# A change to a kernel

A Trainium2 kernel in raw Bass. Each change is traced through the code before it is run; then its result is given, and at the end why.

## The inputs

From the reference program:

~~~python
D_MODEL = 1024
BATCH = 1
SEQ = 512
DEPTH = 1
DEC_BATCH = 8
DEC_SEQ = 16
PAST_LEN = 512
CHUNK = 64
Q_BLOCK = 128
HEAD_DIM = 64
A_HEADS = 8
A_KV_HEADS = 2
A_REP = A_HEADS // A_KV_HEADS
IDX_HEADS = 4
IDX_DIM = 64
TOPK_MAX = 256
B_HEADS = 8
N_BRANCH = 2
ROPE_THETA = 10000.0
N_EXPERTS = 16
N_GROUPS = 4
EXP_PER_GROUP = N_EXPERTS // N_GROUPS
TOP_K = 2
D_EXPERT = 512
RMS_EPS = 1e-6
A_WIDTH = A_HEADS * HEAD_DIM
B_WIDTH = B_HEADS * HEAD_DIM
IN_SIZES = (A_WIDTH, A_KV_HEADS * HEAD_DIM, A_KV_HEADS * HEAD_DIM, IDX_HEADS * IDX_DIM, IDX_DIM,
            IDX_HEADS, B_WIDTH, B_WIDTH, B_WIDTH, N_BRANCH * D_MODEL)
N_IN = sum(IN_SIZES)
kernel_name = "hybrid_dsa_stickbreak_moe_stream_step"
_drawn_inputs = setup_inputs
def setup_inputs(seed: int = 0) -> dict:
    key = jax.random.key(seed)
    ks = jax.random.split(key, 24)
    def nrm(k, shape, scale):
        return jax.random.normal(k, shape, jnp.float32) * scale
    return {
        "x_prompt": nrm(ks[0], (BATCH, SEQ, D_MODEL), 1.0),
        "x_sample": nrm(ks[1], (DEC_BATCH, DEC_SEQ, D_MODEL), 1.0),
        "cache_a_k": nrm(ks[2], (DEPTH, DEC_BATCH, PAST_LEN, A_KV_HEADS, HEAD_DIM), 1.0),
        "cache_a_v": nrm(ks[3], (DEPTH, DEC_BATCH, PAST_LEN, A_KV_HEADS, HEAD_DIM), 1.0),
        "cache_idx_k": nrm(ks[4], (DEPTH, DEC_BATCH, PAST_LEN, IDX_DIM), 1.0),
        "cache_b_k": nrm(ks[5], (DEPTH, DEC_BATCH, PAST_LEN, B_HEADS, HEAD_DIM), 1.0),
        "cache_b_v": nrm(ks[6], (DEPTH, DEC_BATCH, PAST_LEN, B_HEADS, HEAD_DIM), 1.0),
        "c_prompt": nrm(ks[7], (BATCH, D_MODEL), 1.0),
        "c_sample": nrm(ks[8], (DEC_BATCH, D_MODEL), 1.0),
        "norm1_g": 1.0 + nrm(ks[9], (DEPTH, D_MODEL), 0.02),
        "norm2_g": 1.0 + nrm(ks[10], (DEPTH, D_MODEL), 0.02),
        "w_ada": nrm(ks[11], (DEPTH, D_MODEL, 6 * D_MODEL), 0.5 * D_MODEL ** -0.5),
        "b_ada": nrm(ks[12], (DEPTH, 6 * D_MODEL), 0.01),
        "w_in": nrm(ks[13], (DEPTH, D_MODEL, N_IN), D_MODEL ** -0.5),
        "qn_g": 1.0 + nrm(ks[14], (DEPTH, HEAD_DIM), 0.02),
        "kn_g": 1.0 + nrm(ks[15], (DEPTH, HEAD_DIM), 0.02),
        "w_branch_a": nrm(ks[16], (DEPTH, A_WIDTH, D_MODEL), A_WIDTH ** -0.5),
        "w_branch_b": nrm(ks[17], (DEPTH, B_WIDTH, D_MODEL), B_WIDTH ** -0.5),
        "w_out": nrm(ks[18], (DEPTH, D_MODEL, D_MODEL), D_MODEL ** -0.5),
        "w_router": nrm(ks[19], (D_MODEL, N_EXPERTS), D_MODEL ** -0.5),
        "b_router": nrm(ks[20], (N_EXPERTS,), 0.01),
        "w_exp_gate": nrm(ks[21], (DEPTH, N_EXPERTS, D_MODEL, D_EXPERT), D_MODEL ** -0.5),
        "w_exp_up": nrm(ks[22], (DEPTH, N_EXPERTS, D_MODEL, D_EXPERT), D_MODEL ** -0.5),
        "w_exp_down": nrm(ks[23], (DEPTH, N_EXPERTS, D_EXPERT, D_MODEL), D_EXPERT ** -0.5),
    }
def setup_inputs(seed=0):
    import zlib
    import numpy as np
    out = dict(_drawn_inputs(seed))
    spreads = {}
    factors = {'norm1_g': 2.948, 'qn_g': 8.0, 'kn_g': 3.014}
    for name, (base, spread) in spreads.items():
        noise = np.random.default_rng([zlib.crc32(name.encode()), seed]).standard_normal(out[name].shape)
        drawn = base * np.exp(spread * noise) if base else spread * noise
        out[name] = __import__('jax').numpy.asarray(drawn.astype(out[name].dtype))
    for name, factor in factors.items():
        out[name] = (out[name] * factor).astype(out[name].dtype)
    return out
~~~

## The kernel

This version passes the check below. Parts that the changes do not touch are left out, as marked.

~~~python
from contextlib import ExitStack
import numpy as np
import concourse.bass as bass
from concourse import mybir
F32 = mybir.dt.float32
BF16 = mybir.dt.bfloat16
I32 = mybir.dt.int32
U32 = mybir.dt.uint32
ALU = mybir.AluOpType
ACT = mybir.ActivationFunctionType
X = mybir.AxisListType.X
P = 128
D = 1024
KD = D // P
SEQ = 512
DEC_B, DEC_S, PAST = 8, 16, 512
NT = SEQ // P + DEC_B * DEC_S // P
TOK = NT * P
SMP = NT - 1
HD = 64
# ... lines 21 to 24 left out
NE, NG, EPG = 16, 4, 4
# ... lines 26 to 35 left out
OUT_OF_REACH = -3.0e38
# ... lines 37 to 44 stand in the diff
SLAB = 4096
# ... lines 46 to 51 left out
O_OA = O_VA + 640
# ... lines 53 to 59 stand in the diff
O_ST = O_MB + 960
O_TMP = O_ST + 180
N_TMP = 9830
MEM = O_TMP + N_TMP
def host_constants():
    i = np.arange(P)
    ident = np.eye(P, dtype=np.float32)
    neg_tri = -(i[:, None] >= i[None, :]).astype(np.float32)
    neg_ones = -np.ones((P, P), np.float32)
    own = (i[:, None] // DEC_S) == (i[None, :] // DEC_S)
    own_batch = np.where(own, 0.0, OUT_OF_REACH).astype(np.float32)
# ... lines 71 to 89 stand in the diff
    cb[:, 256:384] = np.where((i[None, :] // CHUNK) <= (i[:, None] // CHUNK), 0.0, -BIG)
# ... lines 91 to 107 left out
def build(nc, a, o, scratch):
    ctx = ExitStack()
    with ctx:
        def sem(name):
            return ctx.enter_context(nc.semaphore(name))
        mem = ctx.enter_context(nc.sbuf_tensor("mem", [P, MEM], F32))
        ps = ctx.enter_context(nc.psum_tensor("ps", [P, 8 * 512], F32))
        def view(at, n, pat=None, **dims):
            v = mem[:, at:at + n]
            return v if pat is None else v.rearrange(pat, **dims)
        def bview(at, n, pat=None, **dims):
# ... lines 119 to 144 left out
        ident = view(O_CF, 128)
# ... lines 146 to 151 left out
        eps = view(O_CF + 544 + UNITS, 1)
# ... lines 153 to 162 stand in the diff
        before_b = bview(O_CB + 192, 128)
        ones_b = bview(O_CB + 256, 128)
        pick_b = bview(O_CB + 320, 1024, "p (b n) -> p b n", b=DEC_B)
# ... lines 166 to 169 left out
        st = O_ST
# ... lines 171 to 234 left out
        rt = O_TMP + 4096
# ... lines 236 to 260 left out
        in_job_w = view(O_TMP + 7168 + 5 * P + 15 * UNITS, 10 * UNITS, "p (c j) -> p c j", j=UNITS)
# ... lines 262 to 294 stand in the diff
            return ps[:, 512 * i:512 * i + n]
        xp = a["x_prompt"].rearrange("b s d -> (b s) d")
# ... lines 297 to 304 stand in the diff
        def out_rows(name, t):
# ... lines 306 to 309 left out
        def slab_moves(s, n):
# ... lines 311 to 329 left out
            if s[0] in ("ak", "av"):
                v = f.rearrange("p (b c n) -> p b c n", b=DEC_B, c=4)
                src = a["cache_a_k" if s[0] == "ak" else "cache_a_v"][0].rearrange("b (c p) h d -> b p c (h d)", p=P)
# ... lines 333 to 459 left out
        def result(eng, key):
            eng.wait_ge(full[place[key][0]], nfull[key])
            return bank(place[key][0])
        def was_read(eng, key):
            eng.wait_ge(free[place[key][0]], place[key][1] + 1)
# ... lines 465 to 474 stand in the diff
        ro_st = (ro_st0, ro_st1)
        act_did, dve_did, pool_did = sem("act_did"), sem("dve_did"), sem("pool_did")
        (rows_zero, m9_first, modT_ready, hT_act, hT_dve) = (
            sem(n) for n in "rows_zero m9_first modT_ready hT_act hT_dve".split())
        (s9_ready, s9T_ready, m9_raw, m9_ready, h_sums, h_ready, sq_ready, ss10_ready,
         rms10_ready, ro_ready, qibd_ready, relu_used, kbt_ready, vb_ready, mask_ready) = (
            sem(n) for n in "s9_ready s9T_ready m9_raw m9_ready h_sums h_ready sq_ready ss10_ready "
                            "rms10_ready ro_ready qibd_ready relu_used "
                            " kbt_ready vb_ready mask_ready".split())
        (qabd_ready, nmax_ready, exp_ready, prob_ready, pT_act, pT_dve, av_done) = (
            sem(n) for n in " qabd_ready nmax_ready exp_ready prob_ready pT_act pT_dve av_done".split())
        (qbbd_ready, z_full, l_ready, sp_ready, cum_full, att_ready, kcT_act, kcT_dve, bv_done, ob_ready, ob_full,
         zq_full, zq_ready) = (
            sem(n) for n in "qbbd_ready z_full l_ready sp_ready cum_full att_ready kcT_act kcT_dve bv_done ob_ready "
                            "ob_full zq_full zq_ready".split())
        (sg_ready, gb_ready, merged, merge_read, x1_ready, sum2_ready, h2_ready, h2T_ready, e_in, e_out,
         sel_ready, jobs_ready, slots_ready, wo_done) = (
# ... lines 492 to 499 stand in the diff
        gx_ld = [sem(f"gate_half_loaded{g}") for g in range(2)]
# ... lines 501 to 513 stand in the diff
                self.eng, self.s, self.n = eng, s, 0
# ... lines 515 to 517 left out
            def settle(self):
                self.eng.wait_ge(self.s, self.n)
        def two_banks(sl):
            return ps[:, 512 * sl:512 * sl + 1024].rearrange("p (g n) -> p g n", g=2)
        def bcast(v, shape, axis):
            return v.unsqueeze(axis).broadcast_to(shape)
# ... lines 524 to 541 left out
        def _(sp):
# ... lines 543 to 545 left out
            for n, s in enumerate(slabs):
                if n >= NSLAB:
                    sp.wait_ge(slab_used, n - NSLAB + 1)
                for dst, src in slab_moves(s, n):
                    sp.dma_start(dst, src).then_inc(slab_ld[n % NSLAB], 16)
                if s == ("b", XB - 1):
                    sp.wait_ge(av_done, NA)
                    for w, n_ in enumerate(("cache_b_k", "cache_b_v")):
                        sp.dma_start(xb[w], a[n_][0, XB].rearrange("(c p) h d -> p c (h d)", p=P)).then_inc(xb_ld, 16)
                if n == NSLAB + 1:
                    sp.dma_start(view(O_CB, NCB // 2), a["const_b"]).then_inc(cb_ld, 16)
                if s == ("brb",):
                    sp.wait_ge(bv_done, NB)
                    sp.wait_ge(rows_st, 160)
                    for g in range(2):
# ... lines 561 to 567 stand in the diff
                expert_part(0, w)
            expert_part(1, 0)
            sp.wait_ge(wo_done, 1)
# ... lines 571 to 573 left out
            sp.wait_ge(e_in, 1)
            expert_part(2, 1)
# ... lines 576 to 589 stand in the diff
            g = nc.gpsimd
            for n_, at in (("b_ada", 0), ("norm1_g", 48), ("norm2_g", 56)):
                row = a[n_].rearrange("a (r n) -> (a r) n", n=P)
                pool.dma_start(rows_t[at:at + row.shape[0]], row).then_inc(rows_ld, 16)
            pool.wait_ge(rows_zero, 1)
            for i, n_ in enumerate(("qn_g", "kn_g")):
                pool.dma_start(rows_t[64 + i:65 + i, 0:HD], a[n_]).then_inc(rows_ld, 16)
            pool.wait_ge(slab_ld[1], 16)
            pool.dma_start(rot, a["rotary"]).then_inc(rot_ld, 16)
            def second_scale(i):
# ... lines 600 to 603 left out
                g.tensor_tensor(m, m, g9[:, i - 8, :], ALU.mult).then_inc(m9_ready, 1)
            g.memset(zeros, 0.0).then_inc(zeros_ready, 1)
            for t in range(NT):
# ... lines 607 to 613 stand in the diff
                pool.dma_start(out_rows("av", t), va[:, t, :]).then_inc(rows_st, 16)
# ... lines 615 to 619 left out
            for j in range(4):
                pool.dma_start(dst[j], m9[32 * j:32 * j + NCOND, 0:4, :]).then_inc(mod_st, 16)
# ... lines 622 to 636 left out
            for i in range(16):
# ... lines 638 to 642 left out
                g.tensor_tensor(mergedT[:, m, 320 * h:320 * h + 320], gb[i % 2][0], gb[i % 2][1],
                                ALU.add).then_inc(merged, 1)
# ... lines 645 to 651 stand in the diff
            for t in range(NT):
                pool.wait_ge(h2_ready, 2 * t + 2)
                pool.dma_start(h2d[P * t:P * t + P, :], h2[t % 2]).then_inc(h2_st[t % 2], 16)
            for t in range(NT):
                pool.dma_start(yd[P * t:P * t + P, :], x1[:, t, :]).then_inc(x1_st, 16)
            pool.wait_ge(slots_ready, 1)
            pool.wait_ge(h2_st[0], 48)
            pool.wait_ge(h2_st[1], 32)
# ... lines 660 to 707 stand in the diff
            pool.wait_ge(kb_st[0], 48)
            pool.wait_ge(kb_st[1], 32)
        @block.scalar
        def _(act):
# ... lines 712 to 779 left out
            for m in range(4):
                for h in range(2):
                    r = result(act, ("qb", m, h))
                    read(("qb", m, h), s.activation(qbT[:, m, 320 * h:320 * h + 320], r[:, 0:320], ACT.Copy,
                                                    scale=HD ** -0.5))
# ... lines 785 to 789 left out
            for j in range(4):
                r = result(act, ("idxT", j))
# ... lines 792 to 798 stand in the diff
# ... lines 799 to 926 left out
            for t in range(NT + 1):
# ... lines 928 to 944 left out
                if t < NT:
# ... lines 946 to 948 left out
                    s.activation(rstd2[:, t:t + 1], ssum2[:, t:t + 1], ACT.Sqrt, scale=1.0 / D, bias=eps).then_inc(sum2_ready, 1)
# ... lines 950 to 952 left out
            act.wait_ge(entries_ready, 1)
            s.activation(at_pos, at_pos_b, ACT.Copy).then_inc(at_pos_ready, 1)
            act.wait_ge(unit_w_ready, 1)
# ... lines 956 to 976 stand in the diff
            v = nc.vector
            def step(ins):
                own(ins)
                own.settle()
# ... lines 981 to 1005 left out
            for half in range(2):
# ... lines 1007 to 1020 left out
                wide = [P, 4, DEC_B, DEC_S]
# ... lines 1022 to 1029 left out
            for t in range(NT):
                x_ = tok[:, t, 0:960].rearrange("p (h d) -> p h d", d=HD)
# ... lines 1032 to 1053 left out
            for h in range(IH):
                for par in range(2):
                    src = featT[HD * (h % 2):HD * (h % 2) + HD, 5 + h // 2, SEQ:TOK].rearrange(
# ... lines 1057 to 1123 left out
            def sample_query(n):
# ... lines 1125 to 1128 left out
                if n < 8:
                    dst = qa_bd[hs, :, HD * h + DEC_S * k:HD * h + DEC_S * k + DEC_S]
                    src = featT[hs, k, SEQ:TOK]
                else:
                    dst, src = qb_bd[hs, :, k, DEC_S * h:DEC_S * h + DEC_S], qbT[hs, k, SEQ:TOK]
# ... lines 1134 to 1291 left out
            lg, aff, bi, ing, bm, oh1, oh2, pr, sb, t1, t2 = (R3[k] for k in "lg aff bi ing bm oh1 oh2 pr sb t1 t2".split())
# ... lines 1293 to 1297 left out
            dve.wait_ge(e_out, 100)
# ... lines 1299 to 1307 stand in the diff
            own(v.tensor_tensor(R4["s"], b4[:, :, :, 2], b4[:, :, :, 3], ALU.min))
# ... lines 1309 to 1337 left out
            dve.wait_ge(h2_st[0], 48)
# ... lines 1339 to 1356 stand in the diff
            for i, oh in enumerate((oh1, oh2)):
                step(v.tensor_tensor(t2, sb, oh, ALU.mult))
                step(v.tensor_reduce(slotf[:, :, i], t2, X, ALU.add))
            entries, wide = slotf.rearrange("p t i -> p (t i)"), [P, 2 * NT, UNITS]
# ... lines 1361 to 1364 left out
            for i in range(2):
                own(v.tensor_tensor(in_job[:, :, i, :], in_job[:, :, 2, :], bcast(entry_part[i], wide, 2), ALU.mult))
# ... lines 1367 to 1385 stand in the diff
                own(v.tensor_tensor(ew[:, :, i], aw[i], rden, ALU.mult))
            own.settle()
# ... lines 1388 to 1400 stand in the diff
            v.tensor_copy(unit_w[:, 0:UNITS], r[:, 0:UNITS]).then_inc(unit_w_ready, 1)
# ... lines 1402 to 1425 stand in the diff
            def slab_wait(s):
# ... lines 1427 to 1433 left out
            def turn4(dst, blocks):
                for k, b in enumerate(blocks):
                    last = tr(dst[:, P * k:P * k + P], b, ident)
                return last
# ... lines 1438 to 1444 left out
            def ada(i, used=1):
                n = slab_wait(("ada", i))
                b = may_fill(("ada", i))
                for k in range(KD + 1):
                    for j in range(4):
                        w, x_ = ((s9T[:, k, :], slab_k[n][:, k, P * j:P * j + P]) if k < KD else
# ... lines 1451 to 1885 left out
            pe.wait_ge(jobs_ready, 1)
            def hold(sm, val):
# ... lines 1888 to 1936 stand in the diff
def _out_shapes():
    p, s = (1, 1, SEQ), (1, DEC_B, DEC_S)
# ... lines 1939 to 1942 left out
def kernel(**inputs):
    import concourse.bacc as bacc
    from concourse.bass_utils import run_bass_kernel_spmd
# ... lines 1946 to 1951 stand in the diff
        a[name] = nc.dram_tensor(f"in_{name}", arr.shape, mybir.dt.from_np(arr.dtype), kind="ExternalInput").ap()
    shapes = _out_shapes()
# ... lines 1954 to 1960 stand in the diff
    return (y[0:SEQ].reshape(1, SEQ, D), y[SEQ:TOK].reshape(DEC_B, DEC_S, D)) + \
        tuple(r.results[0][f"out_{i}"] for i in range(2, len(shapes)))
~~~

## The check

Each version is built for the chip and then run in the instruction-level simulator with its race detector on. The run must end, and the outputs must be finite and agree with the reference within bounds. A version can fail by a data race, a semaphore race, a deadlock, NaN or inf, wrong values, a read of memory that it has not written, or a refusal by the build. The simulator fills memory that was never written with NaN and refuses most reads of bytes that still belong to an earlier tile. The race detector takes semaphore waits and drains, with what follows from them, as order. Queue order serves between TensorE's matmuls and transposes, except in the row-tile case below; on another engine it does not order a compute instruction's write after an earlier compute instruction's read, whatever the distance. It also counts as data races, when nothing orders them, two engines on one PSUM bank and 32-partition quadrant, reads included; two matmuls from different row tiles of one tiling mode into one bank and quadrant; and two Pool instructions in which different Q7 cores both read or both write the same 16 partitions, the cores being counted from each operand's start partition. A wait on an engine's compute instruction covers its earlier compute instructions. Most reads of SBUF or PSUM bytes last written under another tensor's name are refused, padding included.

## Change 1, to the kernel above

~~~diff
--- before.py
+++ after.py
@@ -37,8 +37,13 @@
 TAKEN = -3.39e38
 TAKEN_BELOW = -3.2e38
 COL = dict(qa=0, kvq=512, kiwi=1024, qb=1092, kb=1604, vb=2116, gl=2628)
-UNIT = 64
-UNITS = NE + 2 * TOK // UNIT
+UNIT = 32
+NQ = P // UNIT
+UNITS = 2 * NE + 36
+PAIRS = UNITS // 2
+MOST = TOK // UNIT
+QUART = D // NQ
+ORDER = [EPG * (e % NG) + e // NG for e in range(NE)]
 HALF = D // 2
 NCOND = 1 + DEC_B
 EXP_LN_SET = 6
@@ -53,7 +58,7 @@
 O_OB = O_OA + 2560
 O_H = O_OB + 2560
 O_CF = O_H + 5120
-NCF = 5 * 128 + 16 + 16 + 2 * UNITS + 4 * NT + 4 + 16
+NCF = 5 * 128 + 16 + 16 + UNITS + 4 * NT + MOST + 4 + 16
 O_CB = O_CF + NCF
 NCB = 5 * 128 + 2 * 8 * 128
 O_MB = O_CB + NCB // 2
@@ -71,19 +76,21 @@
     cf = np.zeros((P, NCF), np.float32)
     cf[:, 0:512] = np.concatenate([ident, neg_tri, neg_ones, own_batch], 1)
     cf[:, 512:528] = np.arange(16)
-    cf[:, 528:544] = np.arange(16) // EPG
+    cf[:, 528:544] = np.arange(16) % NG
     cf[:, 544:544 + UNITS] = np.arange(UNITS)
     cf[:, 544 + UNITS] = EPS
     c = 545 + UNITS
     token = np.repeat(np.arange(TOK).reshape(NT, P).T, 2, axis=1)
-    cf[:, c:c + 2 * NT] = 128 * (token // 64)
-    cf[:, c + 2 * NT:c + 4 * NT] = 2 * (token % 64)
+    cf[:, c:c + 2 * NT] = 64 * NQ * (token // 64)
+    cf[:, c + 2 * NT:c + 4 * NT] = NQ * (token % 64)
     c += 4 * NT
-    cf[:, c:c + UNITS] = UNIT * (1 + np.arange(UNITS))
-    cf[:, c + UNITS] = 2 * (TOK + i % UNIT)
-    cf[:, c + UNITS + 1:c + UNITS + 1 + P] = np.arange(P) % UNIT
-    cf[:, c + UNITS + 1 + P] = i // UNIT
-    cf[:, c + UNITS + 2 + P:c + UNITS + 18 + P] = (i[:, None] % 32) == np.arange(16)
+    cf[:, c:c + MOST] = UNIT * (1 + np.arange(MOST))
+    c += MOST
+    for j in range(2):
+        cf[:, c + j] = NQ * (TOK + UNIT * j + i % UNIT)
+    cf[:, c + 2:c + 2 + P] = np.arange(P) % UNIT
+    cf[:, c + 2 + P] = i // UNIT
+    cf[:, c + 3 + P:c + 19 + P] = (i[:, None] % 32) == np.arange(16)
     cb = np.zeros((P, NCB), np.float32)
     cb[:, 0:128] = ident
     cb[:, 128:256] = np.where(i[:, None] < i[None, :], 0.0, -BIG)
@@ -153,10 +160,13 @@
         at = O_CF + 545 + UNITS
         entry_part = [view(at + 2 * NT * i, 2 * NT) for i in range(2)]
         at += 4 * NT
-        job_end, spare_row = view(at, UNITS), view(at + UNITS, 1)
-        iota_p = view(at + UNITS + 1, P)
-        row_half = view(at + UNITS + 1 + P, 1)
-        sum_groups = view(at + UNITS + 2 + P, 16)
+        job_end = view(at, MOST)
+        at += MOST
+        spare_row = [view(at + j, 1) for j in range(2)]
+        iota_p = view(at + 2, P)
+        row_quart = view(at + 2 + P, 1)
+        sum_groups = view(at + 3 + P, 16)
+        assert at + 19 + P == O_CB
         ident_b = bview(O_CB, 128)
         later_b = bview(O_CB + 64, 128)
         chunk_b = bview(O_CB + 128, 128)
@@ -262,33 +272,35 @@
         assert 7168 + 5 * P + 25 * UNITS <= N_TMP
         dest, slot_token = view(O_TMP + 1280, UNITS), view(O_TMP + 1280 + UNITS, UNITS)
         cond_f, cond_i = view(O_TMP + 1280 + 2 * UNITS, UNITS), view(O_TMP + 1280 + 3 * UNITS, UNITS).bitcast(I32)
-        g2_rows = view(O_TMP + 2048, HALF)
-        yw = view(O_TMP + 2688, HALF)
-        cond_row = view(O_TMP + 2048 + HALF, UNITS + TOK // UNIT + 2).bitcast(U32)
-        idx_g2 = view(O_TMP + 2048 + HALF + UNITS + TOK // UNIT + 2, 1).bitcast(U32)
+        assert 4 * UNITS <= 320
+        g2_rows = [view(O_TMP + 2048 + QUART * j, QUART) for j in range(2)]
+        tb = O_TMP + 2560
+        ids = view(tb, 6 * (PAIRS + 3), "p (r k j) -> p r k j", k=3, j=2).bitcast(U32)
+        tb += 6 * (PAIRS + 3)
+        idx_out = [view(tb + 2 * j, 2).bitcast(U32) for j in range(2)]
+        idx_in = [view(tb + 4 + j, 1).bitcast(U32) for j in range(2)]
+        unit_n, unit_0, pairs = view(tb + 6, NE).bitcast(I32), view(tb + 22, NE).bitcast(I32), view(tb + 38, 1).bitcast(I32)
+        unit_w = view(tb + 39, UNITS + MOST)
+        odd_i, odd_f, pairs_f = view(tb + 39 + UNITS + MOST, 1).bitcast(I32), view(tb + 40 + UNITS + MOST, 1), view(tb + 41 + UNITS + MOST, 1)
+        assert tb + 42 + UNITS + MOST <= O_TMP + 4096
         cnt = view(rt + 80, 16); nt = view(rt + 96, 16)
         ends = [view(rt + 128 + 16 * i, 16) for i in range(2)]; base = view(rt + 160, 16)
         brb = view(st, 16)
         sel_b = bview(rt + 290, 80, "p (t e) -> p t e", t=NT)
-        found = view(rt + 330, 2 * NT * UNITS, "p (c j) -> p c j", j=UNITS)
-        over = view(rt + 330, NE * 9, "p (e k) -> p e k", k=9)
-        assert rt + 330 + 2 * NT * UNITS <= O_TMP + 7168
-        ids = view(st, 2 * (UNITS + TOK // UNIT + 2), "p (j a) -> p j a", a=2).bitcast(U32)
-        unit_n = view(st + 96, NE).bitcast(I32)
-        unit_0 = view(st + 112, NE).bitcast(I32)
-        idx_in, idx_out = (view(st + 128 + i, 1).bitcast(U32) for i in range(2))
-        unit_w = view(st + 130, UNITS + TOK // UNIT)
-        assert 130 + UNITS + TOK // UNIT <= 180
+        over = view(rt + 330, NE * (MOST - 2), "p (e k) -> p e k", k=MOST - 2)
+        assert rt + 330 + NE * (MOST - 2) <= O_TMP + 7168
         mw_at = [SLAB * (slab_no[("bra",)] % NSLAB), SLAB * (slab_no[("brb",)] % NSLAB), O_QB, O_QB + SLAB,
                  SLAB * (slab_no[("wo", 0)] % NSLAB), SLAB * (slab_no[("wo", 1)] % NSLAB), O_F, O_QB + 2 * SLAB, O_TMP + N_TMP - SLAB]
         assert O_QB + 3 * SLAB <= 33792 and rt + 330 <= O_TMP + N_TMP - SLAB
         mw = [view(i, SLAB) for i in mw_at]
-        hx = view(O_TMP, HALF)
-        hxT = view(O_TMP + 512, HALF, "p (c r) -> p c r", r=P)
-        sil = [view(O_TMP + 1024 + 128 * i, 128) for i in range(2)]
-        hid = [view(O_TMP + 1280 + 128 * i, 128) for i in range(2)]
-        hidT = [view(O_TMP + 1536 + 128 * i, 128) for i in range(2)]
-        yj = view(33792, HALF)
+        hx = [view(O_TMP + QUART * j, QUART) for j in range(2)]
+        hx_any = view(O_TMP, 2 * QUART)
+        hx_turn = view(O_TMP + 512, QUART)
+        hxT = view(O_TMP + 768, QUART, "p (c r) -> p c r", r=P)
+        sil, hid = view(O_TMP + 1024, P), view(O_TMP + 1152, P)
+        hidT = view(O_TMP + 1600, P)
+        yj = [view(33792 + QUART * j, QUART) for j in range(2)]
+        yj_any, g2_any = view(33792, 2 * QUART), view(O_TMP + 2048, 2 * QUART)
         ysum = [view(1024 * t, 1024) for t in range(NT)]
         zeros = view(O_TMP + 8470, 1024)
         def bank(i, n=512):
@@ -297,8 +309,8 @@
         xs = a["x_sample"].rearrange("b s d -> (b s) d")
         w_in, w_ada = a["w_in"][0], a["w_ada"][0]
         modd, h2d, yd = scratch
-        h2_halves, y_halves = (r.rearrange("r (h n) -> (r h) n", h=2) for r in (h2d, yd))
-        mod_halves = modd.rearrange("c (h n) -> (c h) n", n=HALF)
+        h2_quarts, y_quarts = (r.rearrange("r (h n) -> (r h) n", h=NQ) for r in (h2d, yd))
+        mod_quarts = modd.rearrange("c (h n) -> (c h) n", n=QUART)
         rows2 = {n: (o[i].rearrange("l b s h d -> (l b s) (h d)"), o[j].rearrange("l b s h d -> (l b s) (h d)"))
                  for n, i, j in (("ak", 2, 7), ("av", 3, 8), ("bk", 5, 10), ("bv", 6, 11))}
         rows2["ix"] = (o[4].rearrange("l b s d -> (l b s) d"), o[9].rearrange("l b s d -> (l b s) d"))
@@ -465,10 +477,10 @@
         def read(key, ins):
             ins.then_inc(free[place[key][0]], 1)
         (c_ld, cb_ld, c9_ld, rows_ld, m9_st0, m9_st1, rot_ld, rows_st, kb_st0, kb_st1, bc2_ld,
-         x1_ld,  h2_st0, h2_st1, g2_ld, entries_ready,
+         x1_ld,  h2_st0, h2_st1, entries_ready,
          ro_st0, ro_st1) = (
             sem(n) for n in "c_ld cb_ld c9_ld rows_ld m9_st0 m9_st1 rot_ld rows_st kb_st0 kb_st1 bc2_ld "
-                            "x1_ld h2_st0 h2_st1 g2_ld entries_ready "
+                            "x1_ld h2_st0 h2_st1 entries_ready "
                             "ro_st0 ro_st1".split())
         m9_st, kb_st, h2_st = ((m9_st0, m9_st1), (kb_st0, kb_st1),
                                       (h2_st0, h2_st1))
@@ -492,8 +504,7 @@
             sem(n) for n in "sg_ready gb_ready merged merge_read x1_ready sum2_ready h2_ready h2T_ready e_in "
                             "e_out sel_ready jobs_ready slots_ready wo_done".split())
         later_ready = sem("later_ready")
-        yw_ready, yw_free = sem("yw_ready"), sem("yw_free")
-        mod_st, x1_st, idx_g2_ready, cond_ready = sem("mod_st"), sem("x1_st"), sem("idx_g2_ready"), sem("cond_ready")
+        mod_st, x1_st, idx_ready, cond_ready = sem("mod_st"), sem("x1_st"), sem("idx_ready"), sem("cond_ready")
         lgs_ready = sem("lgs_ready")
         weights_ready, at_pos_ready, unit_w_ready = (sem(n) for n in "weights_ready at_pos_ready unit_w_ready".split())
         xb_ld = sem("xb_ld")
@@ -501,13 +512,13 @@
         w_ld = [sem(f"expert_part_loaded{i}") for i in range(9)]
         gate_used, up_used, down_used = sem("gate_used"), sem("up_used"), sem("down_used")
         wr_ld, tables_zero = sem("wr_ld"), sem("tables_zero")
-        idx_in_ready, idx_out_ready, hx_ld, x_full, hxT_ready = (
-            sem(n) for n in "idx_in_ready idx_out_ready hx_ld x_full hxT_ready".split())
+        hx_ld, g2_ld, y_st = ([sem(f"{n}{j}") for j in range(2)] for n in ("rows_loaded", "scale_loaded", "rows_added"))
+        x_in, hx_ready, x_full, hxT_ready = (sem(n) for n in "x_in hx_ready x_full hxT_ready".split())
         gate_full, up_full, sil_done, hid_done, hT_full, hidT_done = (
-            [sem(f"{n}{i}") for i in range(2)] for n in "gate_full up_full sil_done hid_done hT_full hidT_done".split())
-        down_full, yj_ready, y_st = (sem(n) for n in "down_full yj_ready y_st".split())
-        held = {e: sem(f"held_{e}") for e in ("act", "dve", "pe", "pool")}
-        zeros_ready, zeros_st, y_all = sem("zeros_ready"), sem("zeros_st"), sem("y_all")
+            sem(n) for n in "gate_full up_full sil_done hid_done hT_full hidT_done".split())
+        down_full, y_go, yj_ready = (sem(n) for n in "down_full y_go yj_ready".split())
+        held = {e: sem(f"held_{e}") for e in ("act", "dve", "pe", "pool", "sp")}
+        zeros_ready = sem("zeros_ready")
         tile_ld = [sem(f"tile_loaded{t}") for t in range(NT)]
         class Own:
             def __init__(self, eng, s):
@@ -561,7 +572,7 @@
                         sp.dma_start(gx[g], by_k(w_in, COL["gl"] + D * g + 512, 512)).then_inc(gx_ld[g], 16)
             def expert_part(e, w):
                 k = 3 * (e % 3) + w
-                src = a[("w_exp_gate", "w_exp_up", "w_exp_down")[w]][0, e].rearrange("(k p) n -> p k n", p=P)
+                src = a[("w_exp_gate", "w_exp_up", "w_exp_down")[w]][0, ORDER[e]].rearrange("(k p) n -> p k n", p=P)
                 sp.dma_start(mw[k].rearrange("p (k n) -> p k n", k=4 if w == 2 else KD), src).then_inc(w_ld[k], 16)
             sp.wait_ge(merge_read, 1)
             for w in range(3):
@@ -576,14 +587,21 @@
             sp.wait_ge(slots_ready, 1)
             sp.wait_ge(h2_st[0], 48)
             sp.wait_ge(h2_st[1], 32)
-            sp.wait_ge(hx_ld, 16)
+            sp.wait_ge(hx_ld[0], 16)
             sp.wait_ge(unit_w_ready, 1)
             expert_part(2, 2)
             for e in range(3, NE):
                 for w, part_used in enumerate((gate_used, up_used, down_used)):
                     sp.wait_ge(part_used, e - 2)
                     expert_part(e, w)
-            sp.wait_ge(y_all, 1)
+            def hold(sm, val):
+                sp.wait_ge(sm, val)
+                sp.sem_inc(held["sp"], 1)
+            n = nc.sync.value_load(pairs[0:1, 0:1], min_val=1, max_val=PAIRS)
+            for j in range(2):
+                hold(y_st[j], n * 16 + 16)
+                hold(hx_ld[j], n * 16 + 48 - 16 * j)
+                hold(g2_ld[j], n * 16 + 16)
         @block.gpsimd
         def _(pool):
             own = Own(pool, pool_did)
@@ -607,7 +625,7 @@
                 pool.wait_ge(ro_ready, t + 1)
                 if t == 0:
                     pool.wait_ge(zeros_ready, 1)
-                    pool.dma_start(yd[TOK:TOK + UNIT, :], zeros[0:UNIT]).then_inc(zeros_st, 16)
+                    pool.dma_start(yd[TOK:TOK + 2 * UNIT, :], zeros[0:2 * UNIT]).then_inc(y_st[1], 16)
                 rs_ = ro[t % 2]
                 pool.dma_start(out_rows("ak", t), rs_[:, 512:640]).then_inc(ro_st[t % 2], 16)
                 pool.dma_start(out_rows("ix", t), rs_[:, 896:960]).then_inc(ro_st[t % 2], 16)
@@ -645,7 +663,7 @@
             pool.wait_ge(merge_read, 1)
             pool.dma_start(x1[:, 0:SMP, :], xp.rearrange("(t p) n -> p t n", p=P)).then_inc(x1_ld, 16)
             pool.dma_start(x1[:, SMP, :], xs).then_inc(x1_ld, 16)
-            pool.dma_start(brb, a["b_router"].unsqueeze(0).broadcast_to([P, NE])).then_inc(y_st, 16)
+            pool.dma_start(brb, a["b_router"].unsqueeze(0).broadcast_to([P, NE])).then_inc(y_st[0], 16)
             own(g.memset(wr, 0.0))
             own.settle()
             pool.dma_start(wr[:, :, 0:NE], a["w_router"].rearrange("(k p) n -> p k n", k=KD)).then_inc(wr_ld, 16)
@@ -660,48 +678,50 @@
             def hold(sm, v):
                 pool.wait_ge(sm, v)
                 pool.sem_inc(held["pool"], 1)
-            def gather(u, n):
-                g.tensor_copy(idx_in, ids[:, u, 0:1].rearrange("p j a -> p (j a)")).then_inc(idx_in_ready, 1)
-                hold(idx_in_ready, n)
-                pool.indirect_dma_start(hx, None, h2_halves,
-                                        bass.IndirectOffsetOnAxis(ap=idx_in, axis=0)).then_inc(hx_ld, 16)
-            def gather_scale(u, n):
-                g.tensor_copy(idx_g2, cond_row[:, u]).then_inc(idx_g2_ready, 1)
-                hold(idx_g2_ready, n)
-                pool.indirect_dma_start(g2_rows, None, mod_halves,
-                                        bass.IndirectOffsetOnAxis(ap=idx_g2, axis=0)).then_inc(g2_ld, 16)
-            gather(slice(0, 1), 1)
-            pool.wait_ge(x_full, 1)
-            gather(slice(1, 2), 2)
-            pool.sem_inc(yw_free, 1)
+            def gather(j, at):
+                pool.indirect_dma_start(hx[j], None, h2_quarts, bass.IndirectOffsetOnAxis(ap=at, axis=0)).then_inc(hx_ld[j], 16)
+            def gather_scale(j, at):
+                pool.indirect_dma_start(g2_rows[j], None, mod_quarts,
+                                        bass.IndirectOffsetOnAxis(ap=at, axis=0)).then_inc(g2_ld[j], 16)
+            gather(0, ids[:, 0, 0, 0:1])
+            gather(1, ids[:, 0, 0, 1:2])
+            for j in range(2):
+                pool.wait_ge(hx_ld[j], 16)
+                pool.sem_inc(x_in, 1)
+                pool.wait_ge(hx_ready, j + 1)
+                gather(j, ids[:, 1, 0, j:j + 1])
             pool.wait_ge(cond_ready, 1)
             pool.wait_ge(mod_st, 64)
             pool.wait_ge(m9_st[0], 64)
-            gather_scale(slice(0, 1), 1)
+            for j in range(2):
+                gather_scale(j, ids[:, 1, 1, j:j + 1])
+            pool.wait_ge(hx_ld[0], 32)
+            pool.sem_inc(x_in, 1)
+            pool.wait_ge(hx_ready, 3)
+            gather(0, ids[:, 2, 0, 0:1])
+            pool.wait_ge(hx_ld[1], 32)
+            pool.sem_inc(x_in, 1)
             pool.wait_ge(x1_st, 16 * NT)
-            pool.wait_ge(zeros_st, 16)
-            for e in range(NE):
-                n = g.value_load(unit_n[0:1, e:e + 1], min_val=1, max_val=TOK // UNIT)
-                at = g.value_load(unit_0[0:1, e:e + 1], min_val=0, max_val=UNITS - 1)
-                with pool.Fori(0, n) as i:
-                    u = at + i
-                    hold(x_full, u + 2)
-                    gather(bass.ds(u + 2, 1), u + 3)
-                    hold(y_st, u * 16 + 16)
-                    g.tensor_copy(idx_out, ids[:, bass.ds(u, 1), 1:2].rearrange("p j a -> p (j a)")).then_inc(idx_out_ready, 1)
-                    hold(yw_ready, u + 1)
-                    hold(g2_ld, u * 16 + 16)
-                    g.tensor_tensor(yj, yw, g2_rows, ALU.mult).then_inc(yj_ready, 1)
-                    hold(idx_out_ready, u + 1)
-                    hold(yj_ready, u + 1)
-                    pool.sem_inc(yw_free, 1)
-                    pool.indirect_dma_start(y_halves, bass.IndirectOffsetOnAxis(ap=idx_out, axis=0), yj, None,
-                                            compute_op=ALU.add).then_inc(y_st, 16)
-                    gather_scale(bass.ds(u + 1, 1), u + 2)
-            hold(y_st, (at + n) * 16 + 16)
-            hold(hx_ld, (at + n) * 16 + 32)
-            hold(g2_ld, (at + n) * 16 + 16)
-            pool.sem_inc(y_all, 1)
+            pool.wait_ge(y_st[0], 16)
+            pool.wait_ge(y_st[1], 16)
+            pool.wait_ge(jobs_ready, 1)
+            n = g.value_load(pairs[0:1, 0:1], min_val=1, max_val=PAIRS)
+            with pool.Fori(0, n) as i:
+                for j in range(2):
+                    hold(g2_ld[j], i * 16 + 16)
+                    hold(y_st[j], i * 16 + 16)
+                    pool.sem_inc(y_go, 1)
+                    g.tensor_copy(idx_out[j], ids[:, bass.ds(i + 2, 1), 1:3, j].rearrange("p r k -> p (r k)")).then_inc(idx_ready, 1)
+                    hold(hx_ready, i * 2 + j + 4)
+                    g.tensor_copy(idx_in[1 - j], ids[:, bass.ds(i + 2 + j, 1), 0, 1 - j]).then_inc(idx_ready, 1)
+                    hold(idx_ready, i * 4 + 2 * j + 2)
+                    gather(1 - j, idx_in[1 - j])
+                    hold(hx_ld[j], i * 16 + 48)
+                    pool.sem_inc(x_in, 1)
+                    hold(yj_ready, i * 2 + j + 3)
+                    pool.indirect_dma_start(y_quarts, bass.IndirectOffsetOnAxis(ap=idx_out[j][:, 1:2], axis=0), yj[j], None,
+                                            compute_op=ALU.add).then_inc(y_st[j], 16)
+                    gather_scale(j, idx_out[j][:, 0:1])
             pool.wait_ge(rows_st, 160)
             pool.wait_ge(ro_st[0], 96)
             pool.wait_ge(ro_st[1], 64)
@@ -792,7 +812,7 @@
                 read(("idxT", j), s.activation(idxT[:, j, :], r, ACT.Copy))
             act.wait_ge(ro_st[0], 96)
             act.wait_ge(ro_st[1], 64)
-            act.wait_ge(zeros_st, 16)
+            act.wait_ge(y_st[1], 16)
             for h in range(IH):
                 r = result(act, ("sdot", h))
                 read(("sdot", h), s.activation(relu[0][:, h, 0:PAST], r, ACT.Relu))
@@ -956,21 +976,25 @@
             def hold(sm, val):
                 act.wait_ge(sm, val)
                 act.sem_inc(held["act"], 1)
+            def copy_rows(at):
+                s.activation(hx_turn, hx_any[:, at], ACT.Copy).then_inc(hx_ready, 1)
+            act.wait_ge(x_in, 1)
+            copy_rows(slice(0, QUART))
+            act.wait_ge(x_in, 2)
+            act.wait_ge(x_full, 1)
+            copy_rows(slice(QUART, 2 * QUART))
+            act.wait_ge(jobs_ready, 1)
             for e in range(NE):
-                if e == 0:
-                    act.wait_ge(jobs_ready, 1)
-                n = s.value_load(unit_n[0:1, e:e + 1], min_val=1, max_val=TOK // UNIT)
+                n = s.value_load(unit_n[0:1, e:e + 1], min_val=2, max_val=MOST + 1)
                 at = s.value_load(unit_0[0:1, e:e + 1], min_val=0, max_val=UNITS - 1)
                 with act.Fori(0, n) as i:
                     u = at + i
-                    for c in range(2):
-                        hold(gate_full[c], u + 1)
-                        s.activation(sil[c], bank(1 + 2 * c, 128), ACT.Silu).then_inc(sil_done[c], 1)
-                    hold(down_full, u + 1)
-                    hold(yw_free, u + 1)
-                    s.activation(yw, bank(7), ACT.Copy, scale=unit_w[:, bass.ds(u, 1)]).then_inc(yw_ready, 1)
+                    hold(gate_full, u + 1)
+                    s.activation(sil, bank(1, P), ACT.Silu).then_inc(sil_done, 1)
+                    hold(x_in, u + 3)
+                    hold(x_full, u + 2)
+                    copy_rows(bass.ds((u & 1) * QUART, QUART))
                 act.sem_inc(gate_used, 1)
-                act.sem_inc(down_used, 1)
         @block.vector
         def _(dve):
             own = Own(dve, dve_did)
@@ -1299,9 +1323,9 @@
             step(v.tensor_reduce(rsm, aff, X, ALU.add))
             step(v.reciprocal(rrc, rsm))
             step(v.tensor_tensor(aff, aff, bcast(rrc, full3, 2), ALU.mult))
-            dve.wait_ge(y_st, 16)
+            dve.wait_ge(y_st[0], 16)
             step(v.tensor_tensor(bi, aff, bcast(brb, full3, 1), ALU.add))
-            b4 = bi.rearrange("p t (g e) -> p t g e", e=EPG)
+            b4 = bi.rearrange("p t (e g) -> p t g e", g=NG)
             own(v.tensor_tensor(R4["p"], b4[:, :, :, 0], b4[:, :, :, 1], ALU.max))
             own(v.tensor_tensor(R4["q"], b4[:, :, :, 0], b4[:, :, :, 1], ALU.min))
             own(v.tensor_tensor(R4["r"], b4[:, :, :, 2], b4[:, :, :, 3], ALU.max))
@@ -1339,18 +1363,15 @@
             dve.wait_ge(h2_st[1], 32)
             r = result(dve, "cnt")
             step(v.tensor_copy(cnt, r[:, 0:NE]))
-            wide = [P, NE, 9]
-            step(v.tensor_tensor(over, bcast(job_end[:, 0:9], wide, 1), bcast(cnt, wide, 2), ALU.is_lt))
+            wide = [P, NE, MOST - 2]
+            step(v.tensor_tensor(over, bcast(job_end[:, 1:MOST - 1], wide, 1), bcast(cnt, wide, 2), ALU.is_lt))
             step(v.tensor_reduce(nt, over, X, ALU.add))
-            step(v.tensor_scalar(nt, nt, 1.0, None, ALU.add))
+            step(v.tensor_scalar(nt, nt, 2.0, None, ALU.add))
             njobs = nt
             step(v.tensor_tensor_scan(ends[0], njobs, njobs, 0.0, ALU.add, ALU.max))
             end = ends[0]
             step(v.tensor_tensor(base, end, njobs, ALU.subtract))
-            own(v.tensor_copy(unit_n, njobs))
             own(v.tensor_copy(unit_0, base))
-            own.settle()
-            dve.sem_inc(jobs_ready, 1)
             step(v.tensor_scalar(base, base, float(UNIT), None, ALU.mult))
             r = result(dve, "pre")
             step(v.tensor_tensor(sb, r[:, 0:NT * NE].rearrange("p (t e) -> p t e", t=NT), bcast(base, full3, 1), ALU.add))
@@ -1367,19 +1388,32 @@
             own(v.tensor_tensor(at_pos_b, bcast(iota_p, [P, 2 * NT, P], 1), bcast(entry_pos, [P, 2 * NT, P], 2), ALU.is_equal))
             own.settle()
             dve.sem_inc(entries_ready, 1)
+            own(v.memset(ids, 0))
+            step(v.tensor_copy(odd_i, end[:, NE - 1:NE]))
+            step(v.tensor_scalar(odd_i, odd_i, 1, None, ALU.bitwise_and))
+            step(v.tensor_copy(odd_f, odd_i))
+            own(v.tensor_tensor(pairs_f, end[:, NE - 1:NE], odd_f, ALU.add))
+            step(v.tensor_tensor(nt[:, NE - 1:NE], nt[:, NE - 1:NE], odd_f, ALU.add))
+            own(v.tensor_scalar(pairs, pairs_f, 0.5, None, ALU.mult))
+            own(v.tensor_copy(unit_n, nt))
+            own.settle()
+            dve.sem_inc(jobs_ready, 1)
             for i, oh in enumerate((oh1, oh2)):
                 step(v.tensor_tensor(t2, aff, oh, ALU.mult))
                 step(v.tensor_reduce(aw[i], t2, X, ALU.add))
             step(v.tensor_tensor(den, aw[0], aw[1], ALU.add))
             r = result(dve, "slots")[:, 0:3 * UNITS].rearrange("p (a j) -> p a j", a=3)
-            own(v.memset(ids[:, UNITS:UNITS + 2, :], 0))
+            by_pair = [t_.rearrange("p (r j) -> p r j", j=2) for t_ in (slot_token, dest, cond_f)]
             step(v.tensor_copy(slot_token, r[:, 0, :]))
             step(v.tensor_tensor(slot_token, slot_token, r[:, 1, :], ALU.add))
-            own(v.tensor_scalar(ids[:, 0:UNITS, 0], slot_token, row_half, None, ALU.add))
+            own(v.tensor_scalar(ids[:, 0:PAIRS, 0, :], by_pair[0], row_quart, None, ALU.add))
             own(v.tensor_scalar(dest, r[:, 2, :], -1.0, None, ALU.add))
             own.settle()
-            step(v.scalar_tensor_tensor(dest, dest, spare_row, slot_token, ALU.mult, ALU.subtract))
-            step(v.tensor_scalar(ids[:, 0:UNITS, 1], dest, -1.0, row_half, ALU.mult, ALU.add))
+            for j in range(2):
+                own(v.scalar_tensor_tensor(by_pair[1][:, :, j], by_pair[1][:, :, j], spare_row[j], by_pair[0][:, :, j], ALU.mult,
+                                           ALU.subtract))
+            own.settle()
+            step(v.tensor_scalar(ids[:, 2:PAIRS + 2, 2, :], by_pair[1], -1.0, row_quart, ALU.mult, ALU.add))
             dve.sem_inc(slots_ready, 1)
             step(v.reciprocal(rden, den))
             for i in range(2):
@@ -1388,13 +1422,12 @@
             own(v.tensor_tensor(in_job_w, in_job[:, :, 2, :], bcast(ew.rearrange("p t i -> p (t i)"), wide, 2), ALU.mult))
             own.settle()
             dve.sem_inc(weights_ready, 1)
-            step(v.tensor_scalar(cond_f, slot_token, 2.0 * (SEQ - DEC_S), 0.0, ALU.subtract, ALU.max))
+            step(v.tensor_scalar(cond_f, slot_token, float(NQ * (SEQ - DEC_S)), 0.0, ALU.subtract, ALU.max))
             step(v.tensor_copy(cond_i, cond_f))
-            step(v.tensor_scalar(cond_i, cond_i, (2 * DEC_S).bit_length() - 1, None, ALU.logical_shift_right))
+            step(v.tensor_scalar(cond_i, cond_i, (NQ * DEC_S).bit_length() - 1, None, ALU.logical_shift_right))
             step(v.tensor_copy(cond_f, cond_i))
-            step(v.tensor_scalar(cond_f, cond_f, 12.0, 10.0, ALU.mult, ALU.add))
-            own(v.memset(cond_row[:, UNITS:UNITS + 2], 0))
-            own(v.tensor_scalar(cond_row[:, 0:UNITS], cond_f, row_half, None, ALU.add))
+            step(v.tensor_scalar(cond_f, cond_f, 6.0 * NQ, 5.0 * NQ, ALU.mult, ALU.add))
+            own(v.tensor_scalar(ids[:, 1:PAIRS + 1, 1, :], by_pair[2], row_quart, None, ALU.add))
             own.settle()
             dve.sem_inc(cond_ready, 1)
             r = result(dve, "slot_w")
@@ -1402,24 +1435,41 @@
             def hold(sm, val):
                 dve.wait_ge(sm, val)
                 dve.sem_inc(held["dve"], 1)
-            def turn_x():
-                v.tensor_copy(hxT, bank(0).rearrange("p (c r) -> p c r", c=4)).then_inc(hxT_ready, 1)
+            def rows_turned():
+                v.tensor_copy(hxT, bank(0, QUART).rearrange("p (c r) -> p c r", c=2)).then_inc(hxT_ready, 1)
+            def hidden_turned(u):
+                hold(hT_full, u)
+                v.tensor_copy(hidT, bank(5, P)).then_inc(hidT_done, 1)
+            def scaled_rows(u):
+                hold(down_full, u)
+                hold(y_go, u)
+                at = bass.ds(((u + 1) & 1) * QUART, QUART)
+                v.scalar_tensor_tensor(yj_any[:, at], bank(7, QUART), unit_w[:, bass.ds(u - 1, 1)], g2_any[:, at], ALU.mult,
+                                       ALU.mult).then_inc(yj_ready, 1)
+            def unit(u, before=True):
+                if before:
+                    hidden_turned(u)
+                hold(sil_done, u + 1)
+                hold(up_full, u + 1)
+                v.tensor_tensor(hid, sil, bank(2, P), ALU.mult).then_inc(hid_done, 1)
+                hold(x_full, u + 2)
+                rows_turned()
+                if before:
+                    scaled_rows(u)
+            dve.sem_inc(yj_ready, 2)
             dve.wait_ge(x_full, 1)
-            turn_x()
+            rows_turned()
             for e in range(NE):
-                n = v.value_load(unit_n[0:1, e:e + 1], min_val=1, max_val=TOK // UNIT)
-                at = v.value_load(unit_0[0:1, e:e + 1], min_val=0, max_val=UNITS - 1)
-                with dve.Fori(0, n) as i:
-                    u = at + i
-                    for c in range(2):
-                        hold(sil_done[c], u + 1)
-                        hold(up_full[c], u + 1)
-                        v.tensor_tensor(hid[c], sil[c], bank(2 + 2 * c, 128), ALU.mult).then_inc(hid_done[c], 1)
-                        hold(hT_full[c], u + 1)
-                        v.tensor_copy(hidT[c], bank(5)[:, P * c:P * c + P]).then_inc(hidT_done[c], 1)
-                    hold(x_full, u + 2)
-                    turn_x()
+                n = v.value_load(unit_n[0:1, e:e + 1], min_val=2, max_val=MOST + 1)
+                at = v.value_load(unit_0[0:1, e:e + 1], min_val=2 if e else 0, max_val=UNITS - 1)
+                unit(at, before=e > 0)
+                if e:
+                    dve.sem_inc(down_used, 1)
+                with dve.Fori(1, n) as i:
+                    unit(at + i)
                 dve.sem_inc(up_used, 1)
+            hidden_turned(at + n)
+            scaled_rows(at + n)
         @block.tensor
         def _(pe):
             mm, tr = nc.tensor.matmul, nc.tensor.transpose
@@ -1888,49 +1938,57 @@
                 pe.wait_ge(sm, val)
                 pe.sem_inc(held["pe"], 1)
             def turn_x():
-                turn4(bank(0), [hx[:, P * c:P * c + P] for c in range(4)]).then_inc(x_full, 1)
-            def project(w, b, c, done):
+                for c in range(2):
+                    last = tr(bank(0)[:, P * c:P * c + P], hx_turn[:, P * c:P * c + P], ident)
+                last.then_inc(x_full, 1)
+            def project(w, b, done):
                 for k in range(KD):
-                    x_ = hxT[:, k % 4, UNIT * (k // 4):UNIT * (k // 4) + UNIT]
-                    for h in range(2):
-                        last = mm(b[UNIT * h:UNIT * h + UNIT, 0:P], x_, w[:, k, 256 * h + P * c:256 * h + P * c + P],
+                    x_ = hxT[:, k % 2, UNIT * (k // 2):UNIT * (k // 2) + UNIT]
+                    for h in range(NQ):
+                        last = mm(b[UNIT * h:UNIT * h + UNIT, 0:P], x_, w[:, k, P * h:P * h + P],
                                   start=(k == 0), stop=(k == KD - 1), skip_group_check=True)
                 last.then_inc(done, 1)
-            def turn_h(c):
-                tr(bank(5)[:, P * c:P * c + P], hid[c], ident).then_inc(hT_full[c], 1)
-            def down(w, c):
-                for h in range(2):
-                    for n in range(2):
-                        last = mm(bank(7)[UNIT * n:UNIT * n + UNIT, :], hidT[c][:, UNIT * h:UNIT * h + UNIT],
-                                  w[:, 2 * h + c, 512 * n:512 * n + 512], start=(c == 0 and h == 0), stop=(c == 1 and h == 1),
+            def turn_h():
+                tr(bank(5, P), hid, ident).then_inc(hT_full, 1)
+            def down(w):
+                for h in range(NQ):
+                    for n_ in range(NQ):
+                        last = mm(bank(7)[UNIT * n_:UNIT * n_ + UNIT, 0:QUART], hidT[:, UNIT * h:UNIT * h + UNIT],
+                                  w[:, h, QUART * n_:QUART * n_ + QUART], start=(h == 0), stop=(h == NQ - 1),
                                   skip_group_check=True)
-                return last
-            pe.wait_ge(hx_ld, 16)
+                last.then_inc(down_full, 1)
+            def parts(e):
+                return [mw[3 * (e % 3) + w].rearrange("p (k n) -> p k n", k=4 if w == 2 else KD) for w in range(3)]
+            def last_down(u, e):
+                pe.wait_ge(w_ld[3 * (e % 3) + 2], 16 * (e // 3 + 1))
+                hold(hidT_done, u)
+                hold(yj_ready, u + 1)
+                down(parts(e)[2])
+            def unit(u, e, e_before):
+                hold(hxT_ready, u + 1)
+                if e_before is not None:
+                    hold(hid_done, u)
+                project(parts(e)[0], bank(1), gate_full)
+                if e_before is not None:
+                    turn_h()
+                project(parts(e)[1], bank(2), up_full)
+                hold(hx_ready, u + 2)
+                turn_x()
+                if e_before is not None:
+                    last_down(u, e_before)
+            pe.wait_ge(hx_ready, 1)
             turn_x()
             for e in range(NE):
-                n = nc.tensor.value_load(unit_n[0:1, e:e + 1], min_val=1, max_val=TOK // UNIT)
-                at = nc.tensor.value_load(unit_0[0:1, e:e + 1], min_val=0, max_val=UNITS - 1)
-                part = [mw[3 * (e % 3) + w].rearrange("p (k n) -> p k n", k=4 if w == 2 else KD) for w in range(3)]
+                n = nc.tensor.value_load(unit_n[0:1, e:e + 1], min_val=2, max_val=MOST + 1)
+                at = nc.tensor.value_load(unit_0[0:1, e:e + 1], min_val=2 if e else 0, max_val=UNITS - 1)
                 for w in range(2):
                     pe.wait_ge(w_ld[3 * (e % 3) + w], 16 * (e // 3 + 1))
-                with pe.Fori(0, n) as i:
-                    u = at + i
-                    hold(hxT_ready, u + 1)
-                    project(part[0], bank(1), 0, gate_full[0])
-                    project(part[1], bank(2), 0, up_full[0])
-                    project(part[0], bank(3), 1, gate_full[1])
-                    hold(hid_done[0], u + 1)
-                    turn_h(0)
-                    project(part[1], bank(4), 1, up_full[1])
-                    hold(hidT_done[0], u + 1)
-                    pe.wait_ge(w_ld[3 * (e % 3) + 2], 16 * (e // 3 + 1))
-                    down(part[2], 0)
-                    hold(hid_done[1], u + 1)
-                    turn_h(1)
-                    hold(hx_ld, u * 16 + 32)
-                    turn_x()
-                    hold(hidT_done[1], u + 1)
-                    down(part[2], 1).then_inc(down_full, 1)
+                unit(at, e, e - 1 if e else None)
+                with pe.Fori(1, n) as i:
+                    unit(at + i, e, e)
+            hold(hid_done, at + n)
+            turn_h()
+            last_down(at + n, NE - 1)
 _INS = ["x_prompt", "x_sample", "cache_a_k", "cache_a_v", "cache_idx_k", "cache_b_k", "cache_b_v", "c_prompt", "c_sample",
         "norm1_g", "norm2_g", "w_ada", "b_ada", "w_in", "qn_g", "kn_g", "w_branch_a", "w_branch_b", "w_out", "w_router",
         "b_router", "w_exp_gate", "w_exp_up", "w_exp_down"]
@@ -1946,6 +2004,8 @@
     nc = bacc.Bacc("TRN2", target_bir_lowering=False, num_devices=1)
     arrays, a = {}, {}
     given = {n: np.ascontiguousarray(inputs[n]) for n in _INS}
+    given["w_router"] = np.ascontiguousarray(inputs["w_router"][:, ORDER])
+    given["b_router"] = np.ascontiguousarray(inputs["b_router"][ORDER])
     given.update(host_constants())
     for name, arr in given.items():
         arrays[f"in_{name}"] = arr
@@ -1954,7 +2014,7 @@
     outs = [None, None] + [nc.dram_tensor(f"out_{i}", s, F32, kind="ExternalOutput").ap()
                            for i, s in enumerate(shapes) if i >= 2]
     scratch = (nc.dram_tensor("mod_rows", (NCOND, 6 * D), F32).ap(), nc.dram_tensor("h2_rows", (TOK, D), F32).ap(),
-               nc.dram_tensor("out_y", (TOK + UNIT, D), F32, kind="ExternalOutput").ap())
+               nc.dram_tensor("out_y", (TOK + 2 * UNIT, D), F32, kind="ExternalOutput").ap())
     build(nc, a, outs, scratch)
     r = run_bass_kernel_spmd(nc, [arrays], core_ids=[0])
     y = r.results[0]["out_y"]
~~~

### Trace

1. Hunks in order.
- UNIT 64→32; NQ, PAIRS, MOST, QUART and ORDER are new; UNITS = 68, and NCF is rewritten.
- Constant block `cf`: group ids, token ids times NQ, `job_end` of 20 entries, two `spare_row` columns.
- Matching views at `O_CF + 545 + UNITS`.
- O_TMP layout: `hx`, `hx_turn`, `hxT`, `sil`, `hid`, `hidT`, `g2_rows`, `ids`, `idx_out`, `idx_in`, `unit_n`, `unit_0`, `pairs`, `unit_w`, `odd_*`, `pairs_f`; `yj` sits at 33792.
- DRAM views in quarters.
- Semaphores `x_in`, `hx_ready`, `y_go`, `idx_ready`, paired `hx_ld`, `g2_ld`, `y_st`; `zeros_st`, `yw_*`, `y_all` go.
- SP: ORDER in the expert loads, final waits moved here.
- Pool: prologue gathers, then a loop over pairs.
- ACT: silu plus `copy_rows`. DVE routing: job counts, `unit_0`, `jobs_ready` moved later, `ids` in pairs.
- DVE loop: hidden copy, scaled rows. PE loop pipelined by one unit. Host: permuted router, `out_y` now written as `TOK + 2 * UNIT` rows.

2. Constants. NCF = 640+32+68+20+20+4+16 = 800. Positions: 545+68 = 613, +20 = 633, +20 = 653, spare at 653 and 654, iota 655..782, quarter 783, sums 784..799. The assertion `at + 19 + P == O_CB` gives 653+147 = 800 and holds. Growth is 16 words per partition.

3. Are the temporaries disjoint? `hx` 0..511, `hx_turn` 512..767, `hxT` 768..1023, `sil` 1024.., `hid` 1152..1279, `dest` through `cond_i` 1280..1551, `hidT` 1600..1727, `g2_rows` 2048..2559, `ids` 222 words from 2560, the rest up to 2912. `over` is 5666..5953 and overlaps `mw[8]` at 5734, which SP loads only after `slots_ready`. `in_job_w` ends at 9508, under 9830. All builder assertions hold.

4. Counts. `over` compares `job_end[:, 1:MOST - 1]` = 64..608, 18 values, plus 2, which is max(2, ceil(cnt/32)). With cnt = 0 that gives 2, and with 640 it gives 20. The worst sum is two experts of 640: 20+20+28 = 68 = UNITS. An odd total is at most 67, and the odd bump makes it at most 68. `unit_n` is at most 21 = MOST+1. The bounds are right.

5. Router order. The host permutes columns by ORDER, whose entry e is 4*(e%4)+e//4, so column e belongs to group e%4. `cf` has `% NG` and `b4` uses `(e g) -> g e`. The weights load from `ORDER[e]`. Consistent.

6. DVE neighbours around the removed settle. The old text ran `own(v.tensor_copy(unit_n, njobs))`, `own(v.tensor_copy(unit_0, base))`, `own.settle()`, `dve.sem_inc(jobs_ready, 1)` and then the scaling of `base`. Now the text is:
`step(v.tensor_tensor(base, end, njobs, ALU.subtract))`
`own(v.tensor_copy(unit_0, base))`
`step(v.tensor_scalar(base, base, float(UNIT), None, ALU.mult))`
Does anything stand between the copy's read of `base` (rt+160..175) and the in-place write? `step` is `own(ins)` followed by `own.settle()`, so its wait comes after the scaling. The wait before these lines belongs to the subtract's step and covers neither. `own` by itself only counts; the body of its call is left out, but a separate `settle` with `wait_ge(self.s, self.n)` is what waits. So the two instructions are adjacent on the Vector queue with no wait and no drain. The first reads 16 words of `base` and the second writes the same words. The check states that, on an engine other than TensorE, queue order does not order a write after an earlier read. The Trainium skill's page on VectorE perf modes describes a flush gap between operations but says that it is not a data-visibility fence, so it supplies no order to lean on here. This pair is unordered on every run; it depends on no input.

7. Does the surrounding code close it some other way? The next wait is the scaling's own settle, followed by `result(dve, "pre")`. Both lie after the write. The finding stands: a write after a read on `base`.

8. Other new neighbours in that block. `memset(ids, 0)` is settled by the following step before `ids` is written again. `pairs_f` and the bump of `nt` both read `odd_f`; the step's settle covers both before `pairs` and `unit_n` read them. `slot_token` is read by the unsettled `ids` write, but nothing overwrites it afterwards. `dest` is settled before its in-place operation, and the two j halves touch alternate columns. These are ordered.

9. Are loop counters read after they are written? `jobs_ready` now follows a settle over `unit_0`, `pairs` and `unit_n`. ACT, Pool and PE wait for it. SP waits for `slots_ready`, a later DVE signal, which covers it.

10. Pipeline, first trips. Pool gathers both halves, `x_in` 1, ACT copies (`hx_ready` 1), PE turns (`x_full` 1), `x_in` 2, ACT copies again (`hx_ready` 2). PE unit 0 needs `hxT_ready` 1, projects, needs `hx_ready` 2, turns (`x_full` 2). ACT unit 0 needs `x_in` 3, which Pool gives after `hx_ld[0]` 32, and makes `hx_ready` 3. Unit 1: PE needs `hid_done` 1, then `hx_ready` 3, then `last_down(1)` with `yj_ready` 2, met by `dve.sem_inc(yj_ready, 2)`. ACT reaches `hx_ready` 4 with `x_in` 4. Pool trip 0, j=0 raises `y_go` to 1 first, waits `hx_ready` 4, gathers, waits `hx_ld[0]` 48, and gets `yj_ready` 3 from `scaled_rows(1)`. No cycle.

11. Middle and last trips. Pool i=5, j=1 waits `hx_ready` 5*2+1+4 = 15, made by ACT unit 12 (u+3), which needs `x_in` 15; j=0 of that trip set it. At the end, SP wants `hx_ld[0]` n*16+48 and `hx_ld[1]` n*16+32. Buffer 0 has 3 prologue gathers and one per trip, buffer 1 has 2 and one per trip. `y_st[j]` is n*16+16 with the 16 from the router bias or the zero rows. All match. The `ids` row read is at most n-1+3 = 36 of 37.

12. DVE reads `unit_w` as a pointer in `scaled_rows` after `down_full`, which depends on an earlier `hidT_done` issued after the `unit_w` copy; ordered. Bank 7 is refilled by `last_down(u)` only after `yj_ready` u+1, that is `scaled_rows(u-1)`; ordered.

13. Weighing. Capacity, counts, the semaphore protocol and the expert order hold as far as printed. The certain fault is the unsettled `tensor_copy(unit_0, base)` followed by the in-place scaling of `base`, since the settle between them left along with `unit_n`. The values would probably be right, so the race detector is expected to report it first. What remains uncertain is the left-out body of `Own`.

Verdict before the run: it fails with a data race (chance of passing: 9 in 100).

### Result

The version deadlocked.

~~~text
DeadlockException: Deadlock detected!
simulate(): machine quiescent with 5 timeline(s) still parked — deadlock:
  The program has branches, so an instruction said to be still to come may never run.
  Core 0: PL is stuck at I-567 (EventSemaphore, just before kernel.py:716): hx_ready (Sem228) is 50 and must be >= 51. Everything found on this core that adds to it has run; ACT I-2587 (Activation, kernel.py:980) is the last in program order.
  Core 0: PE is stuck at I-12935 (EventSemaphore, just after kernel.py:1956): barrier_Pool_Activation_PE_DVE_SP_release (Sem97) is 0 and must be >= 1. PL I-12942 (EventSemaphore) would add 4, but comes 21 instructions after I-567, where PL is stuck.
  Core 0: DVE is stuck at I-12937 (EventSemaphore, just after kernel.py:1447): barrier_Pool_Activation_PE_DVE_SP_release (Sem97) is 0 and must be >= 1. PL I-12942 (EventSemaphore) would add 4, but comes 21 instructions after I-567, where PL is stuck.
  Core 0: ACT is stuck at I-12933 (EventSemaphore): barrier_Pool_Activation_PE_DVE_SP_release (Sem97) is 0 and must be >= 1. PL I-12942 (EventSemaphore) would add 4, but comes 21 instructions after I-567, where PL is stuck.
  Core 0: SP is stuck at I-272 (EventSemaphore): rows_loaded0 (Sem221) is 416 and must be >= 432. PL I-585 (DMACopy, kernel.py:682) adds 16 on each pass of its loop, and PL is stuck in that loop at I-567.
~~~

## Trying a fix

PL waits for `hx_ready` >= 51 and reads 50; ACT has finished its units. SP's wait `n * 16 + 48` = 432 gives n = 24 pairs, so 48 units. ACT increments twice before its loops and once per unit: 2n + 2 = 50. Pool's `hold(hx_ready, i * 2 + j + 4)` asks 2n + 3 = 51 at i = 23, j = 1, for every n. SP's 416 follows: that trip's gather never goes out. Step 11 checked only a middle trip. A repair must supply one last increment, after Pool's wait for 2n + 2, or it could pass that wait early. ACT can give it once `x_in` reaches 2n + 3. No copy is needed, since no unit uses those rows. Separately, step 6's unsettled read of `base` is mended; this message does not show it.

~~~diff
--- before.py
+++ after.py
@@ -996,4 +996,6 @@
                     copy_rows(bass.ds((u & 1) * QUART, QUART))
                 act.sem_inc(gate_used, 1)
+            hold(x_in, at + n + 3)
+            act.sem_inc(hx_ready, 1)
         @block.vector
         def _(dve):
@@ -1372,5 +1374,5 @@
             end = ends[0]
             step(v.tensor_tensor(base, end, njobs, ALU.subtract))
-            own(v.tensor_copy(unit_0, base))
+            step(v.tensor_copy(unit_0, base))
             step(v.tensor_scalar(base, base, float(UNIT), None, ALU.mult))
             r = result(dve, "pre")
~~~

Pool raises `x_in` to 2n + 3 in j = 0 of its last trip, after its wait for `hx_ready` 2n + 2, so ACT's new wait ends and 2n + 3 arrives without racing. Buffer 0's last read and preceding gather are already waited for. SP's totals then match, as do `y_go` and `yj_ready`. The settled `unit_0` copy closes step 6's pair. The risk is a value error or race hidden by the deadlock. Chance of passing: 83 in 100.

The patched version passed the check.

The patched version passed, not run on a chip. The wait and increment on ACT cure the fault. The added settle was not tested alone; that step 6's pair was unordered is a guess at the left-out body of `Own`.

"Step 11 checked only a middle trip" holds for `hx_ready`; it also compared end totals. "A repair must supply one last increment" is too strong: dropping the unused last gather together with its wait for `hx_ready`, and lowering SP's total for `hx_ld[0]`, would also do. Nor must such an increment come "after Pool's wait for 2n + 2": it is also safe when it is ordered after the 2n + 2 increments which that wait counts, for example behind a wait on ACT for `hx_ready` 2n + 2.

## Why change 1 failed

A wait for more than the total of all increments never passes; the rule follows from what `wait_ge` asks. Before the change Pool waited `hold(x_full, u + 2)`, and PE's `turn_x` ran once before the loops and once per unit, so the last wait equalled the total.

A chip would hang too (not run): the Trainium skill's page on debugging hangs lists unsatisfiable semaphore waits as a cause of hangs.

The trace in hindsight. Step 11 went wrong. It promised last trips but tested `hold(hx_ready, i * 2 + j + 4)` only at i=5, j=1. It then wrote "All match" from the SP totals of `hx_ld` and `y_st`, which assume that Pool reaches the end. Step 10's "No cycle" covered first trips only.

Step 6 called the unsettled `own(v.tensor_copy(unit_0, base))` before the scaling of `base` unordered on every run, and step 13 called it "the certain fault" and expected the race detector to report it first. The run went past these lines to the end of the expert loops and reported only the deadlock. The body of `Own`'s call is not printed, so "certain" was not earned. The patched version settles the copy, so its pass does not decide the point. Step 7 let the finding stand, and step 13 then declared that the semaphore protocol holds.

To carry over. When a loop in one engine waits on a semaphore that another engine raises, compare the highest value waited for on the last trip with the total of all increments, prologue included.
